# A change to a kernel

A Trainium2 kernel in raw Bass. Each change is traced through the code before it is run; then its result is given, and at the end why.

## The inputs

From the reference program:

~~~python
D_MODEL = 1024
BATCH = 1
SEQ = 256
DEPTH = 1
MEM_LEN = 256
NORM_EPS = 1e-6
SSD_HEAD_DIM = 64
SSD_HEADS = D_MODEL // SSD_HEAD_DIM
SSD_INNER = SSD_HEADS * SSD_HEAD_DIM
SSD_GROUPS = 4
SSD_HEADS_PER_GROUP = SSD_HEADS // SSD_GROUPS
SSD_STATE = 128
SSD_CONV = 4
SSD_CHUNK = 128
SSD_CONV_CH = SSD_INNER + 2 * SSD_GROUPS * SSD_STATE
FOX_HEAD_DIM = 128
FOX_HEADS = D_MODEL // FOX_HEAD_DIM
FOX_INNER = FOX_HEADS * FOX_HEAD_DIM
Q_BLOCK = 128
N_BRANCH = 2
IN_SPLITS = (SSD_INNER, SSD_CONV_CH, SSD_HEADS, FOX_INNER, FOX_INNER, FOX_INNER, FOX_HEADS, N_BRANCH * D_MODEL)
IN_COLS = sum(IN_SPLITS)
X_HEADS = 4
X_HEAD_DIM = D_MODEL // X_HEADS
N_EXPERTS = 32
TOP_K = 4
D_EXPERT = D_MODEL
SWIGLU_ALPHA = 1.702
SWIGLU_LIMIT = 7.0
EXPERT_BLOCK = 128
kernel_name = 'hybrid_ssd_fox_moe_layer'
~~~

The reference program's inputs, by name, type and shape:

~~~text
x: float32 [1, 256, 1024]
mem: float32 [1, 256, 1024]
norm_mix_g: float32 [1, 1024]
w_in: float32 [1, 1024, 8216]
conv_w: float32 [1, 4, 2048]
conv_b: float32 [1, 2048]
dt_bias: float32 [1, 16]
a_log: float32 [1, 16]
d_skip: float32 [1, 16]
ssd_norm_g: float32 [1, 1024]
w_ssd_branch: float32 [1, 1024, 1024]
b_forget: float32 [1, 8]
w_fox_branch: float32 [1, 1024, 1024]
b_gates: float32 [1, 2, 1024]
w_out: float32 [1, 1024, 1024]
norm_cross_g: float32 [1, 1024]
norm_mem_g: float32 [1, 1024]
w_cross_q: float32 [1, 1024, 1024]
w_cross_kv: float32 [1, 1024, 2048]
w_cross_o: float32 [1, 1024, 1024]
norm_ffn_g: float32 [1, 1024]
w_router: float32 [1, 1024, 32]
b_router: float32 [1, 32]
w_expert_in: float32 [1, 32, 1024, 2048]
b_expert_in: float32 [1, 32, 2048]
w_expert_out: float32 [1, 32, 1024, 1024]
b_expert_out: float32 [1, 32, 1024]
norm_final_g: float32 [1024]
~~~

## The kernel

This version passes the check below. Parts that the changes do not touch are left out, as marked.

~~~python
from contextlib import ExitStack
import numpy as np
import concourse.bass as bass
from concourse import mybir
D = 1024
S = 256
P = 128
KT = D // P
TB = S // P
SSD_H, SSD_P = 16, 64
SSD_G = 4
FOX_H = 8
X_H, X_D = 4, 256
NE, TOPK = 32, 4
# ... lines 15 to 19 left out
EARLY = 5
# ... lines 21 to 27 left out
def layer_program(nc, x, mem, norm_mix_g, w_in, conv_w, conv_b, dt_bias, a_log, d_skip, ssd_norm_g,
# ... lines 29 to 61 left out
    SPLIT = {"u": 0, "yssd": 4, "mu": 8, "merged": 12, "u2": 16}
# ... lines 63 to 66 left out
    PJ = 3
    with ExitStack() as ctx:
        def sb(name, shape, dt=f32):
            return ctx.enter_context(nc.sbuf_tensor(name, shape, dt))
        def sem(name):
            return ctx.enter_context(nc.semaphore(name))
        PAGE = 2048
        arena = sb("arena", [P, 24 * PAGE])
        arena_at = nc.sbuf_base - 4 * 24 * PAGE
        def page(n, count=PAGE, at=0):
            return arena[:, n * PAGE + at:n * PAGE + at + count]
        def tiles(ap, n):
            return ap.rearrange("p (c t) -> p c t", c=n)
        def rounded(name, first, shape):
            return nc.alloc_sbuf_tensor_at(name, shape, f32r, offset=arena_at + 4 * PAGE * first)
        xin = tiles(page(0), TB)
        memin = tiles(page(1), TB)
        xb = tiles(page(2, 16 * 260), 16)
        cbm = tiles(page(4, 1536, 64), SSD_G)
        PT = page(4, 384, 64)
        xc = tiles(page(5, 2 * PAGE), 16)
# ... lines 88 to 94 stand in the diff
        mtmp = tiles(page(0), KT)
        ft = [page(4, 384, 448 + 384 * j) for j in range(2)]
        negc = page(4, 384, 1216)
        kxT, Vx, qx = tiles(page(6), KT), tiles(page(7), TB), tiles(page(20), KT)
        xp = [page(21, 512, 512 * j) for j in range(2)]
        xPT = page(21, 512, 1024)
        w_raw = nc.alloc_sbuf_tensor_at("w_raw", [P, 2, KT, 256], f32, offset=arena_at + 4 * PAGE * 14)
        raw_w = [w_raw[:, j, :, :] for j in range(2)]
        w_hi = rounded("w_hi", 12, [P, 4, KT, P])
        w_lo = rounded("w_lo", 10, [P, 4, KT, P])
        splits = {}
        for name, first in (("A", 16), ("B", 18), ("C", 8)):
            splits[name] = [rounded(f"{name}_{part}", first + j, [P, KT, S]) for j, part in enumerate(("hi", "lo"))]
        A_, B_, C_ = splits["A"], splits["B"], splits["C"]
        muT = tiles(page(20), KT)
        sq = tiles(page(21), KT)
        xtok = tiles(page(21), TB)
        uT = tiles(page(22), KT)
        hT = tiles(page(23), KT)
        b2 = page(23, 1024)
        def w_at(at, n):
            return page(12, n, at)
        xgs, xgT, glu, sig, lin, actT, ys = (w_at(512 * j, 512) for j in range(7))
        sgT, sg = w_at(3584, 256), w_at(3840, 256)
        b1 = page(22)
        outsb = tiles(page(1), TB)
# ... lines 121 to 127 stand in the diff
        prow2 = late[0:16, 1152:1280]
# ... lines 129 to 146 stand in the diff
        gst = sb("gst", [P, TB, SSD_G])
        mx = sb("mx", [P, 2, 2])
        rsum = sb("rsum", [P, 2, 2])
        rinv = sb("rinv", [P, 2, 2])
        iota = sb("iota", [P, 2, NI])
        iotai = sb("iotai", [P, 2, NI], i32)
        islot = sb("islot", [P, 2, NI])
        ifurther = sb("ifurther", [NE, 2, NI])
        fulls = sb("fulls", [NE, MAX_EXTRA])
        rowi = sb("rowi", [P, 1], i32)
        rowf = sb("rowf", [P, 1])
        table_at = iter(range(0, PAGE, 64))
        def table(n, rows=P):
            at = [next(table_at) for _ in range(n)][0]
            return page(20, 64 * n, at)[0:rows, :]
# ... lines 162 to 164 left out
        v8 = sb("v8", [P, TB, 8])
        i8 = sb("i8", [P, TB, 8], u32)
        i8f = sb("i8f", [P, TB, 8])
        smal = sb("smal", [P, TB, 4])
# ... lines 169 to 171 left out
        ec = sb("ec", [NE, 8])
        pe1, pe2, pb2 = table(1, NE), table(1, NE), table(1, NE)
        ipos = by_block(table(2))
        igate = by_block(table(2))
        sel, selb = table(2), table(1)
# ... lines 177 to 183 stand in the diff
        a_hi_ready, a_lo_ready = sem("a_hi_ready"), sem("a_lo_ready")
        act_drained, dve_drained = sem("act_drained"), sem("dve_drained")
        consts, ld_skip, dsk_ready = sem("consts"), sem("ld_skip"), sem("dsk_ready")
        pool_chain, dve_chain, act_chain = sem("pool_chain"), sem("dve_chain"), sem("act_chain")
# ... lines 188 to 193 left out
        cum_psum, cum_ready = sem("cum_psum"), sem("cum_ready")
# ... lines 195 to 197 left out
        cb_psum, cb_ready = sem("cb_psum"), sem("cb_ready")
        sb_psum, s_diff, s_exp, s_mt, sy_psum = (sem("sb_psum"), sem("s_diff"), sem("s_exp"),
                                                 sem("s_mt"), sem("sy_psum"))
        y_read, gated, gsq = sem("y_read"), sem("gated"), sem("gsq")
        gms_psum, g_root, gst_ready, g_rows, y_normed = (sem("gms_psum"), sem("g_root"), sem("gst_ready"),
                                                         sem("g_rows"), sem("y_normed"))
# ... lines 204 to 241 left out
            return w_eout[0, expert, 2 * t * P:2 * (t + 1) * P, :].rearrange("(c p) n -> p c n", p=P)
        def e_slot(s, outside=False):
            ap = OUTSIDE[s] if outside and s < XN else page(s)
            return ap if s < 8 else ap.rearrange("p (c n) -> p c n", c=2)
# ... lines 246 to 252 stand in the diff
                            (G_CROSS, norm_cross_g[0].rearrange("(c p) -> c p", p=P)),
                            (G_MEM, norm_mem_g[0].rearrange("(c p) -> c p", p=P)),
                            (G_FFN, norm_ffn_g[0].rearrange("(c p) -> c p", p=P)),
                            (G_SSD, ssd_norm_g[0].rearrange("(c p) -> c p", p=P))):
                sp_.dma_start(prow[at:at + src.shape[0], :], src).then_inc(ld_prm, 16)
            sp_.dma_start(prow2[:, :], b_gates[0].rearrange("b (c p) -> (b c) p", p=P)).then_inc(ld_prm, 16)
            def load(u):
                if u >= 2:
                    sp_.wait_ge(w_lo_ready, 2 * (u - 1))
                sp_.dma_start(raw_w[u % 2], units[u][2].rearrange("(k p) n -> p k n", p=P)).then_inc(w_loaded[u % 2], 16)
            def chunk(item, s):
                if item == 1 and s < XN:
                    sp_.dma_start(e_slot(s, True), e_chunk(1, s)).then_inc(x_loaded[s], 16)
                else:
                    sp_.dma_start(e_slot(s), e_chunk(item, s)).then_inc(e_loaded[s], 16)
            load(0)
            load(1)
            sp_.dma_start(memin, mem[0].rearrange("(b p) d -> p b d", p=P)).then_inc(ld_mem, 16)
            for u in range(2, unit("out", 3)):
                load(u)
            sp_.wait_ge(a_lo_ready, SPLIT["merged"] + 4)
# ... lines 274 to 279 left out
            sp_.wait_ge(w_done, 2 * unit("cq", 3) + 2)
            chunk(0, 8)
            sp_.dma_start(b1[0:NE, :], b_ein[0]).then_inc(ld_b1, 16)
# ... lines 283 to 286 left out
            sp_.wait_ge(xo_psum, X_H)
# ... lines 288 to 293 left out
            sp_.wait_ge(w_done, 2 * NU)
            for item, s in ((0, 10), (0, 11), (1, 3), (1, 4), (1, 5), (1, 6)):
                chunk(item, s)
            sp_.wait_ge(tok_psum, 4)
            sp_.dma_start(b2[0:NE, :], b_eout[0]).then_inc(ld_b2, 16)
            def first_chunks(i, outside):
                for s in range(XN):
                    sp_.wait_ge(e_used, 12 * i + (s + 2))
                    sp_.dma_start(e_slot(s, outside), e_chunk(i + 2, s)).then_inc((x_loaded if outside else e_loaded)[s], 16)
            def last_chunks(i):
                for s in range(XN, 12):
                    sp_.wait_ge(e_used, 12 * i + (s + 2))
                    sp_.dma_start(e_slot(s), e_chunk(i + 1, s)).then_inc(e_loaded[s], 16)
# ... lines 307 to 317 left out
            sp_.wait_ge(e_used, 12 * (NE - 1) + 2)
            sp_.dma_start(gfin, norm_final_g.partition_broadcast(P)).then_inc(ld_g, 16)
            sp_.wait_ge(meta_ready, 1)
            n_items = sp_.value_load(meta[0:1, NI:NI + 1], min_val=NE, max_val=MAX_ITEMS)
            with sp_.If(n_items > NE):
                with sp_.Fori(NE, n_items) as i:
                    e = sp_.value_load(meta[0:1, bass.ds(i, 1)], min_val=0, max_val=NE - 1)
                    for s in range(12):
                        sp_.wait_ge(e_used, 12 * i + (s - 10))
                        sp_.dma_start(e_slot(s), e_chunk(e, s)).then_inc(e_loaded[s], 16)
            for tb in range(TB):
                sp_.wait_ge(out_ready, tb + 1)
                sp_.dma_start(out[0, tb * P:(tb + 1) * P, :], outsb[:, tb, :]).then_inc(stored, 16)
            sp_.wait_ge(stored, 16 * TB)
        @block.gpsimd
        def _(pool):
            done = [0]
            def link(ins):
                done[0] += 1
                ins.then_inc(pool_chain, 1)
                pool.wait_ge(pool_chain, done[0])
            nc.gpsimd.memset(ident[:, :], 0.0).then_inc(pool_chain, 1)
# ... lines 340 to 343 left out
            nc.gpsimd.affine_select(out=ident[:, :], in_=ident[:, :], compare_op=ALU.not_equal, fill=1.0,
# ... lines 345 to 347 left out
            for at in (0, 256):
                nc.gpsimd.affine_select(out=tri[:, at:at + P], in_=tri[:, at:at + P], compare_op=ALU.is_ge,
                                        fill=0.0, base=0, pattern=[[1, P]], channel_multiplier=-1).then_inc(consts, 1)
                nc.gpsimd.affine_select(out=fmask[:, at:at + P], in_=fmask[:, at:at + P], compare_op=ALU.is_ge,
# ... lines 352 to 354 left out
            link(nc.gpsimd.iota(iotai[:, :, :], pattern=[[0, 2], [1, NI]], base=0, channel_multiplier=0))
            nc.gpsimd.tensor_copy(iota[:, :, :], iotai[:, :, :]).then_inc(consts, 1)
            link(nc.gpsimd.iota(rowi[:, :], pattern=[[0, 1]], base=0, channel_multiplier=1))
# ... lines 358 to 367 left out
            pool.dma_start(wdf[:, :, 0:16], win[:, C_DT:C_DT + 16].rearrange("(k p) n -> p k n", p=P)).then_inc(ld_small, 16)
            pool.dma_start(wdf[:, :, 16:24], win[:, C_F:C_F + 8].rearrange("(k p) n -> p k n", p=P)).then_inc(ld_small, 16)
            pool.dma_start(bdf[:, 0:16], dt_bias[0].partition_broadcast(P)).then_inc(ld_small, 16)
            pool.dma_start(bdf[:, 16:24], b_forget[0].partition_broadcast(P)).then_inc(ld_small, 16)
            pool.dma_start(alog[:, :], a_log[0].partition_broadcast(P)).then_inc(ld_small, 16)
            pool.dma_start(brt[:, :], b_router[0].partition_broadcast(P)).then_inc(ld_small, 16)
            pool.dma_start(dall[:, :], d_skip[0].partition_broadcast(P)).then_inc(ld_skip, 16)
            pool.dma_start(wrt[:, :, :], w_router[0].rearrange("(k p) n -> p k n", p=P)).then_inc(ld_small, 16)
            pool.wait_ge(ld_skip, 16)
            for j in range(2):
                rows = slice(64 * j, 64 * (j + 1))
                nc.gpsimd.tensor_copy(dsk[rows, :], dall[rows, j:SSD_H:2]).then_inc(dsk_ready, 1)
                pool.wait_ge(dsk_ready, j + 1)
            pool.wait_ge(ld_small, 16 * 7)
            pool.wait_ge(prm_ready, 1)
            nc.gpsimd.tensor_tensor(wrt[:, :, :], wrt[:, :, :],
                                    prm[:, G_FFN:G_FFN + KT].unsqueeze(2).to_broadcast([P, KT, NE]),
                                    ALU.mult).then_inc(wrt_ready, 1)
# ... lines 386 to 392 stand in the diff
        @block.tensor
        def _(pe):
            mm = nc.tensor.matmul
            idn = ident[:, :]
            def transposes(src, n):
# ... lines 398 to 403 stand in the diff
                            last = nc.tensor.transpose(ps[:, 4 + j, at:at + P], src[:, tb, c * P:(c + 1) * P], idn)
                    last.then_inc(tr_psum, 1)
            def mean_squares(squares, count):
                for tb in range(TB):
                    for c in range(KT):
                        if tb == 0 and c % 2 == 0:
                            pe.wait_ge(squares, count + c // 2 + 1)
                        last = mm(ps[:, 3, 508 + tb:509 + tb], sq[:, c, tb * P:(tb + 1) * P], c_d[:, 0:1],
                                  start=(c == 0), stop=(c == KT - 1))
                last.then_inc(ms_psum, 1)
            def inverse_rows(n):
                pe.wait_ge(st_ready, n + 1)
                for tb in range(TB):
                    last = mm(ps[:, 3, tb * P:(tb + 1) * P], st[:, tb:tb + 1].to_broadcast([P, P]), idn,
                              start=True, stop=True)
                last.then_inc(ms_rows, 1)
            def project(name, n, act, ready=None, between=None):
# ... lines 421 to 428 left out
                for j in range(2):
                    o = ps[:, u % PJ, j * 256:(j + 1) * 256]
                    if name in BY_TOKEN:
                        pe.wait_ge(w_lo_ready, 2 * u + 2)
                        slots, rows = slice(2 * (u % 2), 2 * (u % 2) + 2), slice(j * P, (j + 1) * P)
                        for k in range(KT):
# ... lines 435 to 437 left out
                            last = mm(o, a_lo[:, k, rows], wh, start=False, stop=(k == KT - 1))
                    else:
                        pe.wait_ge(w_lo_ready, 2 * u + j + 1)
                        s = (2 * u + j) % 4
                        for k in range(KT):
# ... lines 443 to 446 left out
                            last = mm(o, w_lo[:, s, k, :], a_hi[:, k, :], start=False, stop=(k == KT - 1))
                        if j == 0:
                            last.then_inc(w_done, 1)
                            if between:
# ... lines 451 to 457 stand in the diff
            nc.tensor.transpose(ps[:, 3, 120:136], prow2[:, :], ident[0:16, 0:16]).then_inc(prm_psum, 1)
            pe.wait_ge(prm_ready, 1)
            mean_squares(tr_squared, 0)
            inverse_rows(0)
            project("xbc", 0, A_, (a_lo_ready, SPLIT["u"], 2))
            pe.wait_ge(ld_mem, 16)
# ... lines 464 to 472 left out
            pe.wait_ge(ld_small, 16 * 7)
            pe.wait_ge(normed, 1)
            pe.wait_ge(tr_copied, 8)
            for k in range(KT):
                last = mm(ps[0:24, 4, 0:S], wdf[:, k, :], uT[:, k, :], start=(k == 0), stop=(k == KT - 1))
# ... lines 478 to 480 left out
            for tb in range(TB):
                last = nc.tensor.transpose(ps[:, 5, 32 * tb:32 * tb + 24], dfT[:, tb * P:(tb + 1) * P], ident[0:24, 0:24])
# ... lines 483 to 485 left out
            for j in range(4):
                tb, half = j // 2, j % 2
                pe.wait_ge(xc_ready, 4 * (half + 1))
                for c in range(4):
                    last = nc.tensor.transpose(ps[:, 4 + j, c * P:(c + 1) * P],
                                               xc[:, 4 * half + c, tb * P:(tb + 1) * P], idn)
# ... lines 492 to 501 left out
            pe.wait_ge(xc_ready, 16)
            for g in range(SSD_G):
                pe.wait_ge(xdt_ready, g + 1)
# ... lines 505 to 514 stand in the diff
                        pe.wait_ge(cb_ready, h + 1)
                    else:
                        pe.wait_ge(s_diff, 2 * (h - 1))
# ... lines 518 to 535 stand in the diff
                running_sum(4, SSD_H + h)
                mm(ps[:, 6 + h % 2, 0:P], qT[:, h, 0:P], kT[:, h, 0:P], start=True, stop=True)
                mm(ps[:, 6 + h % 2, P:384], qT[:, h, P:S], kT[:, h, :], start=True, stop=True).then_inc(f_psum, 1)
            pe.wait_ge(s_diff, 2 * SSD_H)
            pe.wait_ge(y_read, 7)
# ... lines 541 to 543 left out
            scores(0)
            project("gate", 0, A_)
            pe.wait_ge(gsq, KT)
            for tb in range(TB):
                for g in range(SSD_G):
                    for j in range(2):
                        last = mm(ps[:, 5, 4 * tb + g:4 * tb + g + 1], sq[:, 2 * g + j, tb * P:(tb + 1) * P],
# ... lines 551 to 556 stand in the diff
                    at = (g % 2) * S + tb * P
# ... lines 558 to 567 stand in the diff
                    project(*FOX_FILL[h], B_, (a_lo_ready, SPLIT["yssd"], 2))
                if h == 1:
                    pe.wait_ge(y_normed, KT)
                y = h - 1
                pe.wait_ge(f_norm, 2 * h)
# ... lines 573 to 578 stand in the diff
                o = ps[:, 5, 0:S]
                mm(o, V[:, 0, y * P:(y + 1) * P], PT[:, 0:S], start=True, stop=False)
                mm(o[:, P:S], V[:, 1, y * P:(y + 1) * P], PT[:, S:384], start=False, stop=True).then_inc(fo_psum, 1)
            for n in range(2, 4):
                project("ssd", n, B_)
# ... lines 584 to 586 left out
            project("ck", 0, B_, (a_lo_ready, SPLIT["mu"], 2))
# ... lines 588 to 590 left out
            project("ck", 1, B_, between=lambda: mean_squares(squared, 0))
            inverse_rows(2)
            project("ck", 2, B_)
            project("ck", 3, B_)
# ... lines 595 to 597 left out
            for h in range(X_H + 1):
# ... lines 599 to 610 left out
                if h >= 1:
                    pe.wait_ge(x_norm, 2 * h)
                    for m in range(TB):
                        for b in range(TB):
                            at = m * S + b * P
                            last = nc.tensor.transpose(ps[:, 3, at:at + P],
                                                       xp[y % 2][:, b * S + m * P:b * S + (m + 1) * P], idn)
                    last.then_inc(xpt_psum, 1)
                if h < X_H:
                    project("cv", h, B_)
# ... lines 621 to 649 left out
            def pair(n):
# ... lines 651 to 732 left out
            def item(i, outside, loads):
                pe.wait_ge(xgt_ready, i + 1)
                for s in range(8):
                    if s < XN:
                        pe.wait_ge((x_loaded if outside else e_loaded)[s], loads)
                    else:
                        pe.wait_ge(e_loaded[s], 16 * i + 16)
                    for b in range(2):
                        for half in range(2):
                            last = mm(ps[64 * half:64 * (half + 1), b, :], xg_cols[:, s % 4, s // 4, :],
                                      e_slot(s, outside)[:, b * DE + 512 * half:b * DE + 512 * (half + 1)],
                                      start=(s == 0), stop=(s == 7))
                    last.then_inc(h_psum if s == 7 else e_used, 2 if s == 0 else 1)
                    if s == 3:
                        pe.wait_ge(selb_ready, i + 1)
                        for b in range(2):
                            for half in range(2):
                                mm(ps[64 * half:64 * (half + 1), b, :], selb[0:NE, :],
                                   b1[0:NE, b * DE + 512 * half:b * DE + 512 * (half + 1)], start=False, stop=False)
                pe.wait_ge(y_ready, i + 1)
                pe.wait_ge(sgt_ready, i + 1)
                scatter().then_inc(e_used, 1)
                gather(i + 2)
                pe.wait_ge(sg_ready, 2 * i + 2)
                for tb in range(TB):
                    last = nc.tensor.transpose(ps[:, 3, tb * P:(tb + 1) * P], sg[:, tb * P:(tb + 1) * P], idn)
                last.then_inc(sgt_psum, 1)
                gathered_transposes(i + 2)
                pe.wait_ge(act_ready, i + 1)
                for m in range(4):
                    last = nc.tensor.transpose(ps[:, 0, m * P:(m + 1) * P], lin[:, m * P:(m + 1) * P], idn)
                last.then_inc(at_psum, 1)
                pe.wait_ge(at_ready, i + 1)
                pe.wait_ge(sgt_ready, i + 2)
                for s in range(8, 12):
                    pe.wait_ge(e_loaded[s], 16 * i + 16)
                    for c in range(2):
                        k = 2 * (s - 8) + c
                        for half in range(2):
                            last = mm(ps[64 * half:64 * (half + 1), 3, :], at_cols[:, k % 4, k // 4, :],
# ... lines 773 to 787 stand in the diff
            pe.wait_ge(y_ready, n_items + 1)
            scatter(acc_done)
        @block.scalar
        def _(act):
            A = nc.scalar.activation
            done = [0]
            def link(ins):
                done[0] += 1
                ins.then_inc(act_chain, 1)
                act.wait_ge(act_chain, done[0])
# ... lines 798 to 816 left out
            def split_act(name, src, dst, ready, count, step):
                for j in range(4):
                    act.wait_ge(ready, count + step * (j + 1))
                    A(dst[0][:, 2 * j:2 * j + 2, :], src[:, 2 * j:2 * j + 2, :], ACT.Copy).then_inc(a_hi_ready, 1)
# ... lines 821 to 827 left out
            def drain(name, n):
# ... lines 829 to 832 left out
                bank = ps[:, u % PJ, :]
# ... lines 834 to 836 left out
                elif name == "z":
                    ins = A(zs[:, 2 * n:2 * n + 2, :], two, ACT.Silu)
                elif name == "q":
                    ins = A(qT[:, 2 * n:2 * n + 2, :], two, ACT.Copy, scale=FOX_SCALE)
                elif name == "cq":
                    ins = A(qx[:, 2 * n:2 * n + 2, :], two, ACT.Copy, scale=X_SCALE)
                else:
                    for j in range(2):
                        c = 2 * n + j
                        ins = A(gate[:, c, :], bank[:, j * S:(j + 1) * S], ACT.Identity,
# ... lines 847 to 853 left out
            split_act("u", uT, A_, normed_tiles, 0, 1)
# ... lines 855 to 872 left out
            link(A(sp[:, :, :], raw[:, :, :], ACT.Abs))
            link(A(sp[:, :, :], sp[:, :, :], ACT.Exp, scale=-1.0))
            A(alog[:, :], alog[:, :], ACT.Exp).then_inc(df_soft, 1)
            A(sp[:, :, :], sp[:, :, :], ACT.Ln, bias=1.0).then_inc(df_soft, 1)
            drain("z", 1)
            step("z", 2)
            step("z", 3)
# ... lines 880 to 886 stand in the diff
                    c = (h - 3) // 2
                    act.wait_ge(gated, c + 1)
                    A(sq[:, c, :], zs[:, c, :], ACT.Square).then_inc(gsq, 1)
            def exps(h):
                act.wait_ge(f_score, 4 * h + 4)
                t = ft[h % 2]
                A(t[:, 0:P], t[:, 0:P], ACT.Exp, bias=mx[:, h % 2, 0:1], accum_out=rsum[:, h % 2, 0:1]).then_inc(f_exp, 1)
                A(t[:, P:384], t[:, P:384], ACT.Exp, bias=mx[:, h % 2, 1:2], accum_out=rsum[:, h % 2, 1:2]).then_inc(f_exp, 1)
            split_weights(unit("gate", 1))
            exps(0)
            drain("gate", 0)
# ... lines 898 to 904 stand in the diff
            for h in range(1, FOX_H + 1):
# ... lines 906 to 911 stand in the diff
                    act.wait_ge(fo_psum, y)
                A(PT, ps[:, 3, 0:384], ACT.Copy).then_inc(pt_copied, 1)
                drain(*FOX_FILL[h])
                act.wait_ge(fo_psum, y + 1)
                if y == 0:
                    act.wait_ge(a_lo_ready, SPLIT["yssd"] + 4)
# ... lines 918 to 924 left out
            for n in range(4):
                step("fox", n)
                if n == 0:
                    act.wait_ge(w_done, 2 * unit("ssd", 3) + 2)
                    split_act("mu", muT, B_, normed, 2, 0)
# ... lines 930 to 943 left out
            split_act("u2", uT, C_, normed_tiles, 4, 1)
# ... lines 945 to 972 left out
            def tokens(tb):
                for half in range(2):
                    act.wait_ge(tok_psum, 2 * half + 2)
# ... lines 976 to 980 left out
            for tb in range(TB):
                A(em[:, tb, :], lg[:, tb, :], ACT.Exp, bias=smal[:, tb, 0:1]).then_inc(ex_ready, 1)
# ... lines 983 to 1010 left out
        def _(dve):
            V_ = nc.vector
            done = [0]
            def link(ins):
                done[0] += 1
                ins.then_inc(dve_chain, 1)
                dve.wait_ge(dve_chain, done[0])
# ... lines 1018 to 1020 left out
            def split_act(name, src, dst, j):
                dve.wait_ge(a_hi_ready, SPLIT[name] + j + 1)
                pair = slice(2 * j, 2 * j + 2)
                V_.tensor_tensor(dst[1][:, pair, :], src[:, pair, :], dst[0][:, pair, :].bitcast(f32),
                                 ALU.subtract).then_inc(a_lo_ready, 1)
            def apply_norm(n, src, dst, gain, name=None, pair=None):
                dve.wait_ge(ms_rows, n + 1)
                for c in range(KT):
                    ins = V_.scalar_tensor_tensor(out=dst[:, c, :], in0=src[:, c, :],
# ... lines 1030 to 1045 left out
            def split_weights(u):
                if u == NU:
                    return
                for j in range(2):
                    p = 2 * u + j
                    dve.wait_ge(w_hi_ready, p + 1)
                    V_.tensor_tensor(w_lo[:, p % 4, :, :], raw_w[u % 2][:, :, j * P:(j + 1) * P],
                                     w_hi[:, p % 4, :, :].bitcast(f32), ALU.subtract).then_inc(w_lo_ready, 1)
# ... lines 1054 to 1056 left out
            def drain(name, n):
# ... lines 1058 to 1061 left out
                bank = ps[:, u % PJ, :]
                two = bank.rearrange("p (a b) -> p a b", a=2)
                pair = slice(2 * n, 2 * n + 2)
# ... lines 1065 to 1072 left out
                elif name == "ssd":
                    ins = V_.tensor_tensor(merged[:, pair, :], two, gate[:, pair, :], ALU.mult)
                elif name == "fox":
                    link(V_.tensor_tensor(mtmp[:, pair, :], two, gate[:, 8 + 2 * n:10 + 2 * n, :], ALU.mult))
                    ins = V_.tensor_tensor(merged[:, pair, :], merged[:, pair, :], mtmp[:, pair, :], ALU.add)
                else:
                    ins = V_.tensor_tensor(hT[:, pair, :], hT[:, pair, :], two, ALU.add)
# ... lines 1080 to 1091 left out
            def conv(n):
                pair = (2 * n, 2 * n + 1)
                for tap in range(1, 4):
                    for c in pair:
                        if tap == 1:
                            dve.wait_ge(conv_begun, c + 1)
                        else:
                            dve.wait_ge(dve_chain, done[0] - 1 if tap == 2 or c == pair[0] else done[0])
                        ins = V_.scalar_tensor_tensor(out=xc[:, c, :], in0=xb[:, c, 1 + tap:1 + tap + S],
                                                      scalar=prm[:, CW + 16 * tap + c:CW + 16 * tap + c + 1],
                                                      in1=xc[:, c, :], op0=ALU.mult, op1=ALU.add)
# ... lines 1103 to 1121 left out
            for tb in range(TB):
                last = V_.tensor_tensor(raw[:, tb, :], ps[:, 5, 32 * tb:32 * tb + 24], bdf[:, :], ALU.add)
# ... lines 1124 to 1127 left out
            link(V_.scalar_tensor_tensor(out=dt[:, :, :], in0=raw[:, :, 0:16], scalar=0.0, in1=sp[:, :, 0:16],
                                         op0=ALU.max, op1=ALU.add))
            for tb in range(TB):
                V_.scalar_tensor_tensor(out=af[:, tb, 0:16], in0=dt[:, tb, :], scalar=-1.0, in1=alog[:, :],
                                        op0=ALU.mult, op1=ALU.mult)
            V_.scalar_tensor_tensor(out=af[:, :, 16:24], in0=raw[:, :, 16:24], scalar=0.0, in1=sp[:, :, 16:24],
                                    op0=ALU.min, op1=ALU.subtract).then_inc(df_ready, 1)
            for j in range(4):
                tb, half = j // 2, j % 2
                dve.wait_ge(xdt_psum, j + 1)
                V_.tensor_tensor(xdt[:, tb, 512 * half:512 * (half + 1)].rearrange("p (h e) -> p h e", e=64),
                                 ps[:, 4 + j, :].rearrange("p (h e) -> p h e", e=64),
                                 dt[:, tb, 8 * half:8 * half + 8].unsqueeze(2).to_broadcast([P, 8, 64]),
                                 ALU.mult).then_inc(xdt_ready, 1)
# ... lines 1142 to 1162 stand in the diff
                if h >= 3 and h % 2 == 1:
                    c = (h - 3) // 2
                    dve.wait_ge(sy_psum, 2 * c + 2)
                    V_.scalar_tensor_tensor(out=ytmp[c % 2], in0=xc[:, c, :], scalar=dsk[:, c:c + 1],
                                            in1=ps[:, 6 + c % 2, 0:S], op0=ALU.mult, op1=ALU.add).then_inc(y_read, 1)
                    dve.wait_ge(y_read, c + 1)
                    V_.tensor_tensor(zs[:, c, :], ytmp[c % 2], zs[:, c, :], ALU.mult).then_inc(gated, 1)
            def scores(h):
                cp, sc, t = ps[:, 4, :], ps[:, 6 + h % 2, :], ft[h % 2]
                dve.wait_ge(f_psum, h + 1)
                if h >= 2:
                    dve.wait_ge(pt_psum, h - 1)
                V_.scalar_tensor_tensor(out=negc[:, 0:P], in0=cp[:, 0:P], scalar=-1.0, in1=fmask[:, 0:P],
                                        op0=ALU.mult, op1=ALU.add)
                link(V_.scalar_tensor_tensor(out=negc[:, P:384], in0=cp[:, 0:S], scalar=-1.0, in1=fmask[:, P:384],
                                             op0=ALU.mult, op1=ALU.add))
                r = SSD_H + h
                V_.scalar_tensor_tensor(out=t[:, 0:P], in0=sc[:, 0:P], scalar=actok[:, 0, r:r + 1], in1=negc[:, 0:P],
                                        op0=ALU.add, op1=ALU.add).then_inc(f_score, 1)
                V_.scalar_tensor_tensor(out=t[:, P:384], in0=sc[:, P:384], scalar=actok[:, 1, r:r + 1],
                                        in1=negc[:, P:384], op0=ALU.add, op1=ALU.add).then_inc(f_score, 1)
                dve.wait_ge(f_score, 4 * h + 2)
                V_.reduce_max(mx[:, h % 2, 0:1], t[:, 0:P], AX.X, negate=True).then_inc(f_score, 1)
                V_.reduce_max(mx[:, h % 2, 1:2], t[:, P:384], AX.X, negate=True).then_inc(f_score, 1)
            def probabilities(h):
                t = ft[h % 2]
                dve.wait_ge(f_exp, 2 * h + 2)
                link(V_.reciprocal(rinv[:, h % 2, :], rsum[:, h % 2, :]))
                V_.tensor_scalar(t[:, 0:P], t[:, 0:P], rinv[:, h % 2, 0:1], None, ALU.mult).then_inc(f_norm, 1)
                V_.tensor_scalar(t[:, P:384], t[:, P:384], rinv[:, h % 2, 1:2], None, ALU.mult).then_inc(f_norm, 1)
            split_weights(unit("gate", 1))
            dve.wait_ge(s_mt, SSD_H)
            scores(0)
            probabilities(0)
# ... lines 1197 to 1202 stand in the diff
                V_.scalar_tensor_tensor(out=zs[:, c, :], in0=zs[:, c, :], scalar=prm[:, G_SSD + c:G_SSD + c + 1],
# ... lines 1204 to 1210 stand in the diff
                    probabilities(h)
                if h == 1:
                    for j in range(4):
                        split_act("yssd", zs, B_, j)
# ... lines 1215 to 1219 left out
                V_.tensor_tensor(C_[1][:, y, :], ps[:, 5, 0:S], C_[0][:, y, :].bitcast(f32), ALU.subtract).then_inc(yf_lo, 1)
# ... lines 1221 to 1224 left out
            for n in range(4):
                split_weights(unit("fox", n) + 1)
                if n == 0:
                    for j in range(4):
                        split_act("mu", muT, B_, j)
                drain("fox", n)
                if n:
                    split_act("merged", merged, A_, n - 1)
            split_act("merged", merged, A_, 3)
# ... lines 1234 to 1240 left out
            def norm_pair(j):
                for c in (2 * j, 2 * j + 1):
                    ins = V_.scalar_tensor_tensor(out=uT[:, c, :], in0=hT[:, c, :], scalar=prm[:, G_CROSS + c:G_CROSS + c + 1],
                                                  in1=ps[:, 3, 0:S], op0=ALU.mult, op1=ALU.mult)
# ... lines 1245 to 1250 left out
            for j in range(2):
                split_act("u2", uT, C_, j)
# ... lines 1253 to 1259 left out
            for h in range(X_H + 1):
                if h < X_H:
# ... lines 1262 to 1266 left out
                    for b in range(TB):
                        t = xp[h % 2][:, S * b:S * (b + 1)]
                        V_.tensor_scalar(t, t, rinv[:, h % 2, b:b + 1], None, ALU.mult).then_inc(x_norm, 1)
                    step("cv", h)
                if h >= 1:
                    y = h - 1
                    dve.wait_ge(ox_hi, h)
                    V_.tensor_tensor(A_[1][:, 2 * y:2 * y + 2, :].rearrange("p a b -> p (a b)"), ps[:, 4 + y % 2, :],
                                     A_[0][:, 2 * y:2 * y + 2, :].rearrange("p a b -> p (a b)").bitcast(f32),
                                     ALU.subtract).then_inc(ox_lo, 1)
# ... lines 1277 to 1290 left out
            V_.tensor_scalar(smal[:, :, 0], v8[:, :, 0], -1.0, None, ALU.mult).then_inc(top_ready, 1)
# ... lines 1292 to 1304 left out
            V_.scalar_tensor_tensor(out=ec[:, 4:4 + MAX_EXTRA], in0=fulls[:, :], scalar=ec[:, 0:1], in1=tri[0:NE, P:P + MAX_EXTRA],
                                    op0=ALU.is_lt, op1=ALU.mult, accum_out=ec[:, 1:2]).then_inc(extra_ready, 1)
            dve.wait_ge(pos_psum, 1)
            dve.wait_ge(msk_ready, 1)
            V_.scalar_tensor_tensor(out=posm[:, :, :], in0=msk[:, :, :], scalar=-(NO_SLOT + 1.0),
                                    in1=ps[:, 0, 0:2 * NE].rearrange("p (a b) -> p a b", a=2),
                                    op0=ALU.mult, op1=ALU.add).then_inc(posm_ready, 1)
# ... lines 1312 to 1330 left out
            V_.tensor_tensor(pe1[:, :], pe2[:, :], ident[0:NE, 0:NI], ALU.add).then_inc(table_ready, 1)
# ... lines 1332 to 1339 left out
            def bias_row(i):
                V_.tensor_copy(selb[0:NE, :], pe1[:, bass.ds(i, 1)].to_broadcast([NE, SLOTS])).then_inc(selb_ready, 1)
            def gathered_columns(i1):
                dve.wait_ge(xgt_psum, i1)
                V_.tensor_tensor(xgT.rearrange("p (m a j) -> p m a j", m=4, a=2),
                                 ps[:, 2, :].rearrange("p (m a j) -> p m a j", m=4, a=2),
                                 prm[:, G_FFN:G_FFN + KT].rearrange("p (a m) -> p m a", a=2).unsqueeze(3).to_broadcast([P, 4, 2, SLOTS]),
                                 ALU.mult).then_inc(xgt_ready, 1)
# ... lines 1348 to 1355 left out
            with dve.Fori(0, n_items) as i:
                dve.wait_ge(xg_psum, i + 1)
                selection(i + 1, i + 2)
                for tb in range(TB):
                    V_.tensor_scalar(sg[:, P * tb:P * (tb + 1)], islot[:, :, :].rearrange("p a b -> p (a b)"),
                                     ipos[:, tb, bass.ds(i, 1)], igate[:, tb, bass.ds(i, 1)],
                                     ALU.is_equal, ALU.mult).then_inc(sg_ready, 1)
# ... lines 1363 to 1366 left out
                V_.scalar_tensor_tensor(out=lin, in0=lin, scalar=1.0, in1=glu, op0=ALU.add, op1=ALU.mult).then_inc(dve_chain, 1)
                dve.wait_ge(dve_chain, 2 * i + (done[0] + 2))
                dve.wait_ge(sig_ready, i + 1)
                V_.tensor_tensor(lin, lin, sig, ALU.mult).then_inc(act_ready, 1)
# ... lines 1371 to 1373 left out
            for tb in range(TB):
# ... lines 1375 to 1377 left out
                V_.scalar_tensor_tensor(out=outsb[:, tb, :], in0=ps[:, 4 + 2 * tb:6 + 2 * tb, :].rearrange("p a b -> p (a b)"),
                                        scalar=smal[:, tb, 1:2], in1=gfin, op0=ALU.mult, op1=ALU.mult).then_inc(out_ready, 1)
# ... lines 1380 to 1396 left out
~~~

## The check

Each version is built for the chip and then run in the instruction-level simulator with its race detector on. The run must end, and the outputs must be finite and agree with the reference within bounds. A version can fail by a data race, a semaphore race, a deadlock, NaN or inf, wrong values, a read of memory that it has not written, or a refusal by the build. The simulator fills memory that was never written with NaN and refuses most reads of bytes that still belong to an earlier tile.

## Change 1, to the kernel above

~~~diff
--- before.py
+++ after.py
@@ -88,7 +88,7 @@
         zs = tiles(page(8), KT)
         xdt = tiles(page(9), TB)
         qT, kT, V = tiles(page(0), KT), tiles(page(1), KT), tiles(page(7), TB)
-        dm = [page(2, 384, 384 * j) for j in range(3)]
+        dm = [page(2, 384, 384 * j) for j in range(4)]
         ytmp = [page(3, 256, 256 * j) for j in range(2)]
         gate = tiles(page(2, 2 * PAGE), 16)
         merged = tiles(page(5), KT)
@@ -121,7 +121,9 @@
         late = sb("late", [P, PAGE])
         fmask = late[:, 0:384]
         c_g = late[:, 384:512]
-        acT = late[0:24, 512:768]
+        late_at = nc.sbuf_base - 4 * PAGE
+        acT = [nc.alloc_sbuf_tensor_at(f"acT_{part}", [24, S], f32r, offset=late_at + 4 * at)
+               for part, at in (("hi", 512), ("lo", 1792))]
         dfT = late[0:24, 1536:1792]
         wdf = late[:, 768:960].rearrange("p (k n) -> p k n", k=KT)
         prow = late[:, 1024:1152]
@@ -129,18 +131,18 @@
         raw, sp, af = (tiles(late[:, at:at + 48], TB) for at in (1280, 1328, 1376))
         dt = tiles(late[:, 1424:1456], TB)
         alog, dall = late[:, 1456:1472], late[:, 1472:1488]
+        dsk, bdf = late[:, 1488:1496], late[:, 1496:1520]
         OUTSIDE = [late[:, :], page(18), page(19), page(16), page(17), page(14), page(15)]
         XN = len(OUTSIDE)
         gfin = late[:, 0:D]
         ident = sb("ident", [P, P])
+        ident_r = sb("ident_r", [24, 24], f32r)
         tri = sb("tri", [P, 384])
         c_d = sb("c_d", [P, P])
         c_s = sb("c_s", [P, P])
         eps = sb("eps", [P, 1])
         prm = sb("prm", [P, 144])
-        bdf = sb("bdf", [P, 24])
         brt = sb("brt", [P, NE])
-        dsk = sb("dsk", [P, KT])
         wrt = sb("wrt", [P, KT, NE])
         actok = sb("actok", [P, TB, 24])
         st = sb("st", [P, TB])
@@ -177,7 +179,8 @@
         meta = sb("meta", [1, NI + 1], i32)
         ps = ctx.enter_context(nc.psum_tensor("ps", [P, 8, 512], f32))
         CW, CB, G_MIX, G_CROSS, G_MEM, G_FFN, G_SSD, B_GATE = 0, 64, 80, 88, 96, 104, 112, 120
-        ld_x, ld_mem, ld_prm, ld_small = sem("ld_x"), sem("ld_mem"), sem("ld_prm"), sem("ld_small")
+        ld_xs = [sem("ld_x0"), sem("ld_x1")]
+        ld_mem, ld_prm, ld_small = sem("ld_mem"), sem("ld_prm"), sem("ld_small")
         w_loaded = [sem("w_loaded0"), sem("w_loaded1")]
         w_hi_ready, w_lo_ready = sem("w_hi_ready"), sem("w_lo_ready")
         w_done = sem("w_done")
@@ -246,7 +249,9 @@
         block = ctx.enter_context(nc.Block())
         @block.sync
         def _(sp_):
-            sp_.dma_start(xin, x[0].rearrange("(b p) d -> p b d", p=P)).then_inc(ld_x, 16)
+            for half in range(2):
+                cols = slice(512 * half, 512 * (half + 1))
+                sp_.dma_start(xin[:, :, cols], x[0][:, cols].rearrange("(b p) d -> p b d", p=P)).then_inc(ld_xs[half], 16)
             for at, src in ((CW, conv_w[0].rearrange("k (c p) -> (k c) p", p=P)),
                             (CB, conv_b[0].rearrange("(c p) -> c p", p=P)),
                             (G_MIX, norm_mix_g[0].rearrange("(c p) -> c p", p=P)),
@@ -386,7 +391,7 @@
             pool.wait_ge(cb_ready, SSD_G)
             for h in range(SSD_H):
                 pool.wait_ge(s_exp, h + 1)
-                nc.gpsimd.tensor_tensor(dm[h % 3], dm[h % 3], cbm[:, h // 4, :], ALU.mult).then_inc(s_mt, 1)
+                nc.gpsimd.tensor_tensor(dm[h % 4], dm[h % 4], cbm[:, h // 4, :], ALU.mult).then_inc(s_mt, 1)
             pool.wait_ge(w_done, 2 * NU)
             nc.gpsimd.memset(ys, 0.0).then_inc(y_ready, 1)
             nc.gpsimd.memset(sgT, 0.0).then_inc(sgt_ready, 1)
@@ -398,6 +403,8 @@
                 for j in range(4):
                     if n:
                         pe.wait_ge(tr_copied, 4 * (n - 1) + j + 1)
+                    elif j % 2 == 0:
+                        pe.wait_ge(ld_xs[j // 2], 16)
                     for c in (2 * j, 2 * j + 1):
                         for tb in range(TB):
                             at = (c % 2) * S + tb * P
@@ -451,7 +458,6 @@
                                 between()
                 last.then_inc(w_done, 2 if name in BY_TOKEN else 1)
             pe.wait_ge(consts, 2)
-            pe.wait_ge(ld_x, 16)
             transposes(xin, 0)
             pe.wait_ge(ld_prm, 16 * 8)
             nc.tensor.transpose(ps[:, 3, 0:120], prow[0:120, :], ident[0:120, 0:120])
@@ -505,10 +511,11 @@
                 mm(ps[:, 4 + g, 0:S], xc[:, 8 + g, 0:P], xc[:, 12 + g, :], start=True, stop=True)
                 mm(ps[:, 4 + g, S:384], xc[:, 8 + g, P:S], xc[:, 12 + g, P:S], start=True, stop=True).then_inc(cb_psum, 1)
             project("z", 3, A_)
-            pe.wait_ge(cum_ready, 2)
+            pe.wait_ge(cum_ready, 3)
             def running_sum(bank, r):
-                return mm(ps[:, bank, 0:S], ident[0:24, r:r + 1].to_broadcast([24, P]), acT[0:24, :],
-                          start=True, stop=True)
+                row = ident_r[0:24, r:r + 1].to_broadcast([24, P])
+                mm(ps[:, bank, 0:S], row, acT[0][:, :], start=True, stop=False)
+                return mm(ps[:, bank, 0:S], row, acT[1][:, :], start=False, stop=True)
             for h in range(SSD_H + 2):
                 if h < SSD_H:
                     if h < 2:
@@ -518,18 +525,22 @@
                     running_sum(4 + h % 2, h).then_inc(sb_psum, 1)
                 if h in SSD_FILL:
                     project(*SSD_FILL[h], A_)
-                if h >= 2:
-                    y, c = h - 2, (h - 2) // 2
-                    if y % 2 == 0:
-                        if c < 2:
-                            pe.wait_ge(cb_ready, SSD_G)
-                        else:
-                            pe.wait_ge(y_read, c - 1)
-                    pe.wait_ge(s_mt, y + 1)
-                    o = ps[(y % 2) * 64:(y % 2) * 64 + 64, 6 + c % 2, :]
-                    mm(o[:, 0:S], xdt[:, 0, y * 64:(y + 1) * 64], dm[y % 3][:, 0:S], start=True, stop=False)
-                    mm(o[:, P:S], xdt[:, 1, y * 64:(y + 1) * 64], dm[y % 3][:, S:384],
-                       start=False, stop=True).then_inc(sy_psum, 1)
+                if h >= 3 and h % 2 == 1:
+                    c = (h - 3) // 2
+                    if c < 2:
+                        pe.wait_ge(cb_ready, SSD_G)
+                    else:
+                        pe.wait_ge(y_read, c - 1)
+                    for keys in range(TB):
+                        for y in (2 * c, 2 * c + 1):
+                            if keys == 0:
+                                pe.wait_ge(s_mt, y + 1)
+                            o = ps[(y % 2) * 64:(y % 2) * 64 + 64, 6 + c % 2, :]
+                            x_y = xdt[:, keys, y * 64:(y + 1) * 64]
+                            if keys == 0:
+                                mm(o[:, 0:S], x_y, dm[y % 4][:, 0:S], start=True, stop=False)
+                            else:
+                                mm(o[:, P:S], x_y, dm[y % 4][:, S:384], start=False, stop=True).then_inc(sy_psum, 1)
             def scores(h):
                 if h >= 1:
                     pe.wait_ge(f_score, 4 * h)
@@ -551,6 +562,8 @@
                                   c_g[:, 0:1], start=(j == 0), stop=(j == 1))
             last.then_inc(gms_psum, 1)
             project("gate", 1, A_)
+            pe.wait_ge(y_read, 8)
+            scores(1)
             pe.wait_ge(gst_ready, 1)
             for g in range(SSD_G):
                 for tb in range(TB):
@@ -558,10 +571,7 @@
                     last = mm(ps[:, 3 + 2 * (g // 2), at:at + P], gst[:, tb, g:g + 1].to_broadcast([P, P]), idn,
                               start=True, stop=True)
             last.then_inc(g_rows, 1)
-            pe.wait_ge(y_read, 8)
             for h in range(1, FOX_H + 1):
-                if h < FOX_H:
-                    scores(h)
                 if FOX_FILL[h][0] == "gate":
                     project(*FOX_FILL[h], A_)
                 else:
@@ -573,6 +583,8 @@
                 for j in range(3):
                     last = nc.tensor.transpose(ps[:, 3, j * P:(j + 1) * P], ft[y % 2][:, j * P:(j + 1) * P], idn)
                 last.then_inc(pt_psum, 1)
+                if h + 1 < FOX_H:
+                    scores(h + 1)
                 pe.wait_ge(pt_copied, y + 1)
                 if y >= 1:
                     pe.wait_ge(yf_lo, y)
@@ -773,15 +785,17 @@
                                       e_slot(s)[:, c, 512 * half:512 * (half + 1)],
                                       start=(k == 0), stop=(k == 7))
                     last.then_inc(e_used if s < 11 else y_psum, 1)
-            item(0, False, 16)
+            def two_items(pair):
+                item(2 * pair, False, 16 * pair + 16)
+                item(2 * pair + 1, True, 16 * pair + 16)
+            with pe.Fori(0, EARLY) as pair:
+                two_items(pair)
             pe.wait_ge(ld_b2, 16)
             for j in range(4):
                 mm(ps[:, 4 + j, :], gtT[:, (j // 2) * P:(j // 2 + 1) * P], b2[0:NE, (j % 2) * 512:(j % 2 + 1) * 512],
                    start=False, stop=False, skip_group_check=True)
-            item(1, True, 16)
-            with pe.Fori(1, NE // 2) as pair:
-                item(2 * pair, False, 16 * pair + 16)
-                item(2 * pair + 1, True, 16 * pair + 16)
+            with pe.Fori(EARLY, NE // 2) as pair:
+                two_items(pair)
             with pe.If(n_items > NE):
                 with pe.Fori(NE, n_items) as i:
                     item(i, False, 16 * i - 16 * (NE // 2 - 1))
@@ -880,7 +894,7 @@
             for h in range(SSD_H + 3):
                 if h < SSD_H:
                     act.wait_ge(s_diff, 2 * h + 2)
-                    A(dm[h % 3], dm[h % 3], ACT.Exp).then_inc(s_exp, 1)
+                    A(dm[h % 4], dm[h % 4], ACT.Exp).then_inc(s_exp, 1)
                 if h in SSD_FILL:
                     step(*SSD_FILL[h])
                 if h >= 3 and h % 2 == 1:
@@ -898,7 +912,6 @@
             act.wait_ge(gms_psum, 1)
             A(gst[:, :, :], ps[:, 5, 0:TB * SSD_G].rearrange("p (a b) -> p a b", a=TB), ACT.Sqrt, bias=eps[:, :]).then_inc(g_root, 1)
             step("gate", 1)
-            split_act("yssd", zs, B_, y_normed, 0, 2)
             def gate_sigmoid(branch):
                 tiles_ = slice(8 * branch, 8 * branch + 8)
                 A(gate[:, tiles_, :], gate[:, tiles_, :], ACT.Sigmoid).then_inc(gate_sig, 1)
@@ -906,6 +919,8 @@
                 split_weights(unit(*FOX_FILL[h]) + 1)
                 if h < FOX_H:
                     exps(h)
+                if h == 1:
+                    split_act("yssd", zs, B_, y_normed, 0, 2)
                 y = h - 1
                 act.wait_ge(pt_psum, y + 1)
                 if y >= 1:
@@ -1142,21 +1157,23 @@
             step("z", 2)
             dve.wait_ge(cum_psum, 1)
             V_.tensor_copy(actok[:, :, :], ps[:, 3, 64:128].rearrange("p (a b) -> p a b", a=2)[:, :, 0:24]).then_inc(cum_ready, 1)
-            V_.tensor_copy(acT, ps[0:24, 3, 256:512]).then_inc(cum_ready, 1)
+            link(V_.tensor_copy(acT[0][:, :], ps[0:24, 3, 256:512]))
+            V_.tensor_tensor(acT[1][:, :], ps[0:24, 3, 256:512], acT[0][:, :].bitcast(f32), ALU.subtract).then_inc(cum_ready, 1)
             for g in range(SSD_G):
                 dve.wait_ge(cb_psum, g + 1)
                 V_.tensor_tensor(cbm[:, g, :], ps[:, 4 + g, 0:384], tri[:, :], ALU.mult).then_inc(cb_ready, 1)
             step("z", 3)
             dve.wait_ge(cum_ready, 2)
             dve.wait_ge(dsk_ready, 2)
+            V_.tensor_copy(ident_r[:, :], ident[0:24, 0:24]).then_inc(cum_ready, 1)
             for h in range(SSD_H + 3):
                 if h < SSD_H:
                     dve.wait_ge(sb_psum, h + 1)
-                    if h >= 3:
-                        dve.wait_ge(sy_psum, h - 2)
-                    V_.tensor_scalar(dm[h % 3][:, 0:S], ps[:, 4 + h % 2, 0:S], actok[:, 0, h:h + 1], 0.0,
+                    if h >= 4:
+                        dve.wait_ge(sy_psum, h - 3)
+                    V_.tensor_scalar(dm[h % 4][:, 0:S], ps[:, 4 + h % 2, 0:S], actok[:, 0, h:h + 1], 0.0,
                                      ALU.subtract, ALU.min).then_inc(s_diff, 1)
-                    V_.tensor_scalar(dm[h % 3][:, S:384], ps[:, 4 + h % 2, P:S], actok[:, 1, h:h + 1], 0.0,
+                    V_.tensor_scalar(dm[h % 4][:, S:384], ps[:, 4 + h % 2, P:S], actok[:, 1, h:h + 1], 0.0,
                                      ALU.subtract, ALU.min).then_inc(s_diff, 1)
                 if h in SSD_FILL:
                     step(*SSD_FILL[h])
@@ -1197,6 +1214,7 @@
             dve.wait_ge(g_root, 1)
             V_.reciprocal(gst[:, :, :], gst[:, :, :]).then_inc(gst_ready, 1)
             split_weights(unit("gate", 2))
+            scores(1)
             dve.wait_ge(g_rows, 1)
             for c in range(KT):
                 g = c // 2
@@ -1204,7 +1222,7 @@
                                         in1=ps[:, 3 + 2 * (g // 2), (g % 2) * S:(g % 2) * S + S],
                                         op0=ALU.mult, op1=ALU.mult).then_inc(y_normed, 1)
             for h in range(1, FOX_H + 1):
-                if h < FOX_H:
+                if 1 < h < FOX_H:
                     scores(h)
                 split_weights(unit(*FOX_FILL[h]) + 1)
                 if h < FOX_H:
~~~

### Trace

1. Hunks in order, facts only.
- `dm` gets four buffers of 384 columns in page 2 instead of three.
- `acT` becomes two f32r tensors [24, 256] at columns 512 and 1792 of `late`; `dsk` and `bdf` move into `late` at 1488:1496 and 1496:1520; `ident_r` [24, 24] f32r is new.
- `ld_x` becomes `ld_xs[0..1]`; the load of `xin` is cut into two column halves, and `transposes` waits by half.
- Pool, ACT and DVE index `dm[h % 4]`; the DVE slot wait becomes `sy_psum >= h - 3` from h = 4.
- PE: `cum_ready` 3, `running_sum` as two f32r matmuls, and the SSD output matmuls run two heads at a time on odd h.
- PE: `scores(1)` goes before the `gst` rows, later `scores(h + 1)` after the transposes of `y`. DVE moves `scores(1)`; ACT moves the `yssd` split after `exps(1)`.
- PE expert loop: items 0 to 9 in a loop of EARLY = 5 pairs, then the `b2` matmuls, then pairs 5 to 15.
- DVE: hi and lo of `acT`, then the copy to `ident_r`, each with its semaphore.

2. Layout of `late`. Apart from `gfin` (0:1024) and the whole of `late` as `OUTSIDE[0]`, the named pieces are 0:384, 384:512, acT hi 512:768, wdf 768:960, prow 1024:1152, prow2 1152:1280, raw/sp/af 1280:1424, dt 1424:1456, alog 1456:1472, dall 1472:1488, dsk 1488:1496, bdf 1496:1520, dfT 1536:1792, acT lo 1792:2048. None of these overlap. `late_at = nc.sbuf_base - 4 * PAGE` stands right after `late`, the same form as `arena_at`. Separate SBUF falls by 128 bytes and grows by 96 per partition.

3. Could the expert chunk that lands in `late` overwrite the moved `dsk` or `bdf` early? `bdf` is read once for `raw`, `dsk` last at c = 7. DVE still reads `fmask`, also in `late`, in `scores(7)`, behind both on its own queue. The chunk already had to come after that. The wait is `sp_.wait_ge(a_lo_ready, SPLIT["merged"] + 4)`; the chunk's own call is among the left-out lines.

4. Input halves. j = 0, 1 read columns 0:512, j = 2, 3 read 512:1024. `elif j % 2 == 0: pe.wait_ge(ld_xs[j // 2], 16)` waits before j = 0 and j = 2. Each DMA has a semaphore of its own, so the partial-count hazard that the Trainium skill's DMA page describes for a shared semaphore does not arise.

5. `dm[3]` is columns 1152:1536 of page 2, formerly `xb` and later `gate` tiles 4 and 5. The convolution is over once PE passes `xc_ready` 16, before any running sum. `gate` unit 2 is projected after all SSD matmuls. Nothing else lives there meanwhile, as `ytmp` is in page 3.

6. Run of the SSD loop. DVE h = 0 to 3 fill four slots with no slot wait. PE h = 3: running sum 3 needs `s_diff` 4; heads 0, 1 need `s_mt` 1, 2 and give `sy_psum` 1, 2. DVE h = 3 then waits `sy_psum` 2, which PE h = 3 gives. DVE h = 4 overwrites slot 0: `sy_psum` 1, head 0's second matmul. PE h = 5 needs `s_diff` 8, all from h up to 3, then `s_mt` 4. DVE h = 6 needs `sy_psum` 3, from PE h = 5; h = 7 needs 4. DVE h = 15 needs 12, given at PE h = 13. PE h = 17 does heads 14, 15 and reaches 16, which DVE h = 17 awaits. No cycle.

7. Does interleaving two open groups in bank 6 or 7 clear partial sums? Even heads write partitions 0:64, odd ones 64:128. The PSUM page says a first matmul clears bits only on the 32-partition quadrants it writes, and groups in different quadrants are independent. The order is start even, start odd, add even, add odd; each accumulates on its own bits. Reuse of the bank waits `y_read >= c - 1`, i.e. the read of c - 2; at c = 2 that is 1.

8. `running_sum`. Hi is written by `link(V_.tensor_copy(acT[0]...))`, which waits for completion; lo then subtracts the bitcast hi from PSUM, one PSUM input and one SBUF input. `cum_ready` goes actok 1, lo 2, `ident_r` 3, all on DVE; PE waits 3. Could that be unreachable? DVE reaches the copy after `step("z", 3)` and `dsk_ready` 2, while PE issues `project("z", 3)` before its wait. It closes there.
The operands are written as f32r by DVE, as `w_lo` is. The lhsT is a step-0 broadcast in f32r; the skill does not say anything against it. `ident` reaches DVE through `consts`, PE and the PSUM results DVE waited for. Precision: hi plus residual against exact ones and zeros keeps the sum close to fp32. The second matmul covers the same columns in the same bank with `start=False`, so it adds.

9. Fox reorder. PE `scores(1)` waits `y_read` 8 (bank 7 free) and `f_score` 4 (bank 4 free). The `gst` rows go to banks 3 and 5, neither touched by scores. DVE `scores(1)` comes after `gst_ready`, so PE can go on to `g_rows`. ft[1] at 832:1216 of page 4 covers `cbm`; `s_mt` 16 was awaited before `scores(0)`.
Middle trip, h = 2: PE waits `f_norm` 4 (probabilities(1), DVE trip 1), transposes y = 1, then `scores(3)` waits `f_score` 12 from DVE `scores(2)`. That needs `f_psum` 3, issued on PE trip 1, and `pt_psum` 1. DVE leaves trip 1 after y = 0's output, which PE issues right after `scores(2)`. Last: h = 6 issues `scores(7)`, h = 7 and 8 issue none; eight scores in all.

10. ACT's moved `yssd` split: does `exps(1)` ahead of it block? It needs `f_score` 8 from DVE `scores(1)`, placed before the `g_rows` wait. `y_normed` follows with no need of ACT. DVE's `probabilities(1)` needs `f_exp` 4, done before ACT's split; DVE's own split follows. The increments of `a_hi_ready` keep their order.

11. Experts. Pair 0 gives loads 16 for items 0 and 1, as the removed literals did; pairs 5 to 15 follow. `b2` is loaded before SP's loops, and no printed wait depends on its matmuls. They add without start into banks 4 to 7, so moving them past nine items only reorders a sum. `gtT` and `scatter` are defined in left-out lines; page 23, which holds `b2`, is no expert slot.

12. Weighing: no wait, slot or bank was found open. The riskiest new access is DVE rewriting `dm[h % 4]` while the paired matmuls read it, and `dve.wait_ge(sy_psum, h - 3)` closes it. What remains is the f32r broadcast operand and the unseen users of `late` and `gtT`. The forecast is a pass.

Verdict before the run: it passes the check (chance of passing: 82 in 100).

### Result

The version passed the check.

## Why change 1 passed

A near version failed with a semaphore race:

~~~text
SemaphoreRace: PE (I-883) waits for semaphore $100 ld_x >= 16, which can be met by SP (I-63) (incremented it to 16) and also by SP (I-64) (incremented it to 32): on hardware the wait may pass after either.
~~~

From that version to this one:

~~~diff
--- before.py
+++ after.py
@@ -180,5 +180,6 @@
         ps = ctx.enter_context(nc.psum_tensor("ps", [P, 8, 512], f32))
         CW, CB, G_MIX, G_CROSS, G_MEM, G_FFN, G_SSD, B_GATE = 0, 64, 80, 88, 96, 104, 112, 120
-        ld_x, ld_mem, ld_prm, ld_small = sem("ld_x"), sem("ld_mem"), sem("ld_prm"), sem("ld_small")
+        ld_xs = [sem("ld_x0"), sem("ld_x1")]
+        ld_mem, ld_prm, ld_small = sem("ld_mem"), sem("ld_prm"), sem("ld_small")
         w_loaded = [sem("w_loaded0"), sem("w_loaded1")]
         w_hi_ready, w_lo_ready = sem("w_hi_ready"), sem("w_lo_ready")
@@ -251,5 +252,5 @@
             for half in range(2):
                 cols = slice(512 * half, 512 * (half + 1))
-                sp_.dma_start(xin[:, :, cols], x[0][:, cols].rearrange("(b p) d -> p b d", p=P)).then_inc(ld_x, 16)
+                sp_.dma_start(xin[:, :, cols], x[0][:, cols].rearrange("(b p) d -> p b d", p=P)).then_inc(ld_xs[half], 16)
             for at, src in ((CW, conv_w[0].rearrange("k (c p) -> (k c) p", p=P)),
                             (CB, conv_b[0].rearrange("(c p) -> c p", p=P)),
@@ -404,5 +405,5 @@
                         pe.wait_ge(tr_copied, 4 * (n - 1) + j + 1)
                     elif j % 2 == 0:
-                        pe.wait_ge(ld_x, 8 * j + 16)
+                        pe.wait_ge(ld_xs[j // 2], 16)
                     for c in (2 * j, 2 * j + 1):
                         for tb in range(TB):
~~~

The place where it could most easily break is the cut load of `xin`. Two DMAs now fill it, each adding 16, and PE needs the first half before the second. In the near version both used `.then_inc(ld_x, 16)` and PE waited `ld_x` at `8 * j + 16`, that is 16 at j = 0 and 32 at j = 2. The message names the wait `>= 16` and the two SP increments, to 16 and to 32: either can meet it, so it does not show that columns 0:512 have landed.

This version gives each half its own semaphore, `.then_inc(ld_xs[half], 16)`, and waits `pe.wait_ge(ld_xs[j // 2], 16)`. One DMA alone can bring each semaphore to 16, so each wait stands for one half. Tiles c = 0 to 3 (j = 0, 1) read columns 0:512; c = 4 to 7 read 512:1024.

The rule comes from the message and from the Trainium skill's DMA page: a DMA's increments arrive per engine, so two DMAs in flight on one semaphore can fill the count early. The original kernel used `ld_x` for one DMA and one wait of 16, which protected it there. No run on a chip is shown.

The trace in hindsight. The forecast was right. Step 4 decided it: own semaphores per half, waits before j = 0 and j = 2, matching the near version's fault. Step 6 recounts correctly: at h = 4 DVE needs `sy_psum` 1, at h = 15 it needs 12, given at PE h = 13. The pass settles, for build and simulator, the f32r step-0 broadcast that step 8 left open and the interleaved groups of step 7. Steps 3 and 11 rested partly on left-out lines: the call of the chunk into `late`, and `gtT` and `scatter`.

To carry over. When one DMA is cut into several and a consumer waits for the parts one by one, check that each part has its own semaphore, or that each later part's increment is ordered after the earlier parts' increments or after the wait for them, since without that order rising thresholds on a shared one do not tell which part has landed.
